# A change to a kernel

A Trainium2 kernel in Tile. Each change is traced through the code before it is run; then its result is given, and at the end why.

## The inputs

From the reference program:

~~~python
D_MODEL = 1024
BATCH = 1
SEQ = 1024
DEPTH = 1
CHUNK = 64
LEFT_CHUNKS = 8
BAND = (LEFT_CHUNKS + 1) * CHUNK
ATT_HEADS = 8
ATT_HEAD_DIM = 64
ATT_WIDTH = ATT_HEADS * ATT_HEAD_DIM
MAX_REL_DIST = 128
SGU_CHUNK = 128
SGU_GROUPS = 4
SGU_WIDTH = 512
SGU_GROUP_DIM = SGU_WIDTH // SGU_GROUPS
N_BRANCHES = 2
IN_WIDTH = 3 * ATT_WIDTH + 2 * SGU_WIDTH + N_BRANCHES * D_MODEL
D_FF = -(-(8 * D_MODEL) // (3 * 256)) * 256
EPS = 1e-6
kernel_name = "hybrid_chunk_attn_sgu_block"
_first_inputs = setup_inputs
_narrow_inputs = setup_inputs
~~~

The reference program's inputs, by name, type and shape:

~~~text
x: float32 [1, 1024, 1024]
norm_mix: float32 [1, 1024]
w_in: float32 [1, 1024, 4608]
att_rel_bias: float32 [1, 8, 257]
sgu_norm_gain: float32 [1, 512]
sgu_norm_bias: float32 [1, 512]
sgu_w: float32 [1, 4, 128, 128]
sgu_b: float32 [1, 4, 128]
w_br_att: float32 [1, 512, 1024]
w_br_sgu: float32 [1, 512, 1024]
b_gate: float32 [1, 2, 1024]
w_out: float32 [1, 1024, 1024]
norm_ffn: float32 [1, 1024]
w_ffn_in: float32 [1, 1024, 5632]
w_ffn_out: float32 [1, 2816, 1024]
norm_final: float32 [1024]
~~~

## The kernel

This version passes the check below.

~~~python
from contextlib import ExitStack
import numpy as np
import concourse.bass as bass
import concourse.tile as tile
from concourse import mybir
from concourse._compat import with_exitstack
from concourse.masks import make_identity
F32 = mybir.dt.float32
F32R = mybir.dt.float32r
AF = mybir.ActivationFunctionType
OP = mybir.AluOpType
P = 128
D = 1024
S = 1024
KB = D // P
HALF = 512
NT = S // P
HEADS = 8
DH = 64
PAIRS = HEADS // 2
BANDT = 5
GROUPS = 4
DFF = 2816
FB = DFF // P
CHUNKS = ((0, 8), (8, 16), (16, 22))
EPS = 1e-6
NEG = -1e30
GELU_A = 0.044715
GELU_C = 0.7978845608028654
@with_exitstack
def encoder_block(ctx: ExitStack, tc: tile.TileContext, xT, w_in, w_v, w_vs, w_att, w_sgu, w_out,
                  w_ffn_in, w_ffn_out, rel, sgu_wT, sgu_rows, sgu_b, vecs, out):
    nc = tc.nc
    PSUM = bass.MemoryType.PSUM
    const = ctx.enter_context(tc.tile_pool(name="const", bufs=1))
    slots = ctx.enter_context(tc.tile_pool(name="slots", bufs=43))
    wpool = ctx.enter_context(tc.tile_pool(name="wpool", bufs=3))
    tmps = ctx.enter_context(tc.tile_pool(name="tmps", bufs=7))
    small = ctx.enter_context(tc.tile_pool(name="small", bufs=4))
    ps_d = ctx.enter_context(tc.tile_pool(name="ps_d", bufs=3, space=PSUM))
    ps_w = ctx.enter_context(tc.tile_pool(name="ps_w", bufs=1, space=PSUM))
    ctx.enter_context(tc.manual_schedule())
    def slot(name, shape=(P, S), dt=F32):
        return slots.tile(list(shape), dt, name=name, tag="slot")
    def tmp(name, shape=(P, HALF), dt=F32):
        return tmps.tile(list(shape), dt, name=name, tag="tmp")
    def dense_ps(name):
        return ps_d.tile([P, HALF], F32, name=name, tag="dense")
    def wide_ps(name, tag, shape=(P, S)):
        return ps_w.tile(list(shape), F32, name=name, tag=tag)
    units = []
    def block(name, src, cols, keep=None):
        units.append(dict(name=name, src=src, cols=cols, keep=keep))
        return units[-1]
    state = {"dma": 0, "split": 0}
    def dma_to(n):
        while state["dma"] < min(n, len(units)):
            u = units[state["dma"]]
            u["raw"] = wpool.tile([P, u["cols"]], F32, name=u["name"] + "_raw", tag="raw", bufs=2)
            nc.sync.dma_start(u["raw"], u["src"])
            state["dma"] += 1
    def split_to(n):
        while state["split"] < min(n, len(units)):
            u = units[state["split"]]
            dma_to(state["split"] + 1)
            for part in ("hi", "lo"):
                if u["keep"]:
                    u[part] = slot(u["name"] + part, (P, u["cols"]), F32R)
                else:
                    u[part] = wpool.tile([P, u["cols"]], F32R, name=u["name"] + part, tag=part)
            nc.scalar.copy(u["hi"], u["raw"])
            nc.gpsimd.tensor_tensor(out=u["lo"], in0=u["raw"], in1=u["hi"].bitcast(F32), op=OP.subtract)
            state["split"] += 1
    def begin(u):
        n = units.index(u)
        split_to(n + 1)
        dma_to(n + 4)
        split_to(n + 3)
    def split(dst, src, lo_engine=None):
        hi, lo = dst
        nc.scalar.copy(hi, src)
        (lo_engine or nc.gpsimd).tensor_tensor(out=lo, in0=src, in1=hi.bitcast(F32), op=OP.subtract)
    def passes(u, k, rhs):
        hi, lo = rhs
        wh, wl = u["hi"][:, k * P:(k + 1) * P], u["lo"][:, k * P:(k + 1) * P]
        return ((wh, hi), (wh, lo), (wl, hi))
    def half_unit(u, rhs, half, ps):
        kc = len(rhs)
        s = slice(half * HALF, (half + 1) * HALF)
        for k in range(kc):
            for i, (w, x) in enumerate(passes(u, k, rhs[k])):
                nc.tensor.matmul(ps, w, x[:, s], start=k == 0 and i == 0, stop=k == kc - 1 and i == 2)
                yield
    def dense(u, rhs, evac):
        begin(u)
        for half in range(2):
            ps = dense_ps(f"{u['name']}_{half}")
            yield from half_unit(u, rhs, half, ps)
            evac(half, slice(half * HALF, (half + 1) * HALF), ps)
    def drain(*gens):
        for g in gens:
            for _ in g:
                pass
    qw, kw, uw = {}, {}, {}
    for j in range(PAIRS):
        qw[j] = block(f"wq{j}", w_in[j], D)
        kw[j] = block(f"wk{j}", w_in[4 + j], D)
        if j == 0:
            vw = [block(f"wv{i}", w_v[i], D, keep=True) for i in range(4)]
    vsw = [block(f"wvs{i}", w_vs[i], D, keep=True) for i in range(4)]
    for g in range(GROUPS):
        uw[g] = block(f"wu{g}", w_in[8 + g], D)
    gw = {}
    bw = {}
    for b, wb in enumerate((w_att, w_sgu)):
        for j in range(KB):
            gw[b, j] = block(f"wg{b}_{j}", w_in[12 + 8 * b + j], D)
            bw[b, j] = block(f"wb{b}_{j}", wb[j], HALF)
    ow = [block(f"wo{j}", w_out[j], D) for j in range(KB)]
    fg, fu, fo = {}, {}, {}
    for c, (c0, c1) in enumerate(CHUNKS):
        for f in range(c0, c1):
            fg[f] = block(f"fg{f}", w_ffn_in[f], D)
            fu[f] = block(f"fu{f}", w_ffn_in[FB + f], D)
        for j in range(KB):
            fo[c, j] = block(f"fo{c}_{j}", w_ffn_out[c][j], (c1 - c0) * P, keep=c == len(CHUNKS) - 1)
    vec = const.tile([P, 40], F32, name="vec")
    nc.sync.dma_start(vec, vecs)
    g_mix, g_ffn, g_fin, b_gate = vec[:, 0:8], vec[:, 8:16], vec[:, 16:24], vec[:, 24:40]
    ident = const.tile([P, P], F32, name="ident")
    make_identity(nc, ident)
    ones = const.tile([P, 1], F32, name="ones")
    nc.gpsimd.memset(ones, 1.0)
    minus_half = const.tile([P, NT], F32, name="minus_half")
    nc.gpsimd.memset(minus_half, -0.5)
    def inverse_rms(name, ss, n):
        a = small.tile([P, n], F32, name=name + "_a", tag="rms_a")
        y = small.tile([P, n], F32, name=name + "_y", tag="rms_y")
        t = small.tile([P, n], F32, name=name + "_t", tag="rms_t")
        nc.vector.tensor_scalar(a, ss, 1.0 / D, EPS, op0=OP.mult, op1=OP.add)
        return newton(y, a, t)
    def newton(y, a, t):
        nc.gpsimd.tensor_tensor(out=y, in0=a, in1=minus_half[:, :a.shape[1]], op=OP.pow)
        nc.vector.tensor_tensor(out=t, in0=y, in1=y, op=OP.mult)
        nc.vector.tensor_tensor(out=t, in0=t, in1=a, op=OP.mult)
        nc.vector.tensor_scalar(t, t, -0.5, 1.5, op0=OP.mult, op1=OP.add)
        nc.vector.tensor_tensor(out=y, in0=y, in1=t, op=OP.mult)
        return y
    def sum_features(name, acc, n, tag="v"):
        ps = wide_ps(name, tag, (P, HALF if tag == "v" else S))
        for i in range(n):
            nc.tensor.matmul(ps[:, i:i + 1], acc[:, i * P:(i + 1) * P], ones, start=True, stop=True)
        return ps[:, :n]
    def spread(name, cols, dst, n, tag="t"):
        ps = wide_ps(name, tag)
        for i in range(n):
            nc.tensor.transpose(ps[:, i * P:(i + 1) * P], cols[:, i:i + 1].to_broadcast([P, P]), ident)
        nc.scalar.copy(dst, ps[:, :n * P])
    dma_to(2)
    xg = []
    acc = slot("acc")
    for k in range(KB):
        xk = slot(f"x{k}")
        nc.sync.dma_start(xk, xT[k * P:(k + 1) * P, :])
        hi, lo = slot(f"xh{k}", dt=F32R), slot(f"xl{k}", dt=F32R)
        nc.scalar.activation(hi, xk, AF.Copy, scale=g_mix[:, k:k + 1])
        nc.vector.scalar_tensor_tensor(lo, xk, g_mix[:, k:k + 1], hi.bitcast(F32), op0=OP.mult, op1=OP.subtract)
        xg.append((hi, lo))
        if k == 0:
            split_to(2)
            nc.scalar.activation(acc, xk, AF.Square)
        else:
            nc.scalar.activation(xk, xk, AF.Square)
            nc.vector.tensor_tensor(out=acc, in0=acc, in1=xk, op=OP.add)
    first = [dense_ps("q0a"), dense_ps("q0b"), dense_ps("k0a"), wide_ps("k0b", "v", (P, HALF))]
    for k in range(KB):
        for i, u in enumerate((qw[0], kw[0])):
            for n, (w, x) in enumerate(passes(u, k, xg[k])):
                for half in range(2):
                    nc.tensor.matmul(first[2 * i + half], w, x[:, half * HALF:(half + 1) * HALF],
                                     start=k == 0 and n == 0, stop=k == KB - 1 and n == 2)
    begin(qw[0])
    begin(kw[0])
    def project(ps, pieces, t):
        for k in range(KB):
            u, i = pieces[k // 2], k % 2
            wh, wl = (u[part][:, i * HALF:(i + 1) * HALF] for part in ("hi", "lo"))
            hi, lo = (x[:, t * P:(t + 1) * P] for x in xg[k])
            for n, (a, b) in enumerate(((hi, wh), (hi, wl), (lo, wh))):
                nc.tensor.matmul(ps, a, b, start=k == 0 and n == 0, stop=k == KB - 1 and n == 2)
                yield
    dma_to(6)
    split_to(6)
    v = [slot(f"v{i}", (P, 2, HALF)) for i in range(NT // 2)]
    rstd = slot("rstd")
    rstd_tok = None
    def head_operands(j):
        return {n: (slot(f"{n}h{j}", dt=F32R), slot(f"{n}l{j}", dt=F32R)) for n in "qk"}
    def head_evac(n, dst, scale):
        def evac(half, s, ps):
            t = tmp(f"{n}t")
            nc.vector.scalar_tensor_tensor(t, ps, scale, rstd[:, s], op0=OP.mult, op1=OP.mult)
            split([d[:, s] for d in dst], t)
        return evac
    qk = {0: head_operands(0)}
    for i in range(NT // 2):
        ps = wide_ps(f"v{i}", "st"[i % 2], (P, 2, HALF))
        for n in range(2):
            drain(project(ps[:, n], vw, 2 * i + n))
            if i == 0 and n == 0:
                rstd_tok = inverse_rms("rms1", sum_features("ss1", acc, NT, "t"), NT)
                keep_tok = const.tile([P, NT], F32, name="rstd_tok")
                nc.vector.tensor_copy(keep_tok, rstd_tok)
                rstd_tok = keep_tok
        if i == 0:
            spread("bc1", rstd_tok, rstd, NT)
            for n, scale, tiles in (("q", DH ** -0.5, first[:2]), ("k", 1.0, first[2:])):
                for half in range(2):
                    head_evac(n, qk[0][n], scale)(half, slice(half * HALF, (half + 1) * HALF), tiles[half])
        for n in range(2):
            t = 2 * i + n
            nc.scalar.activation(v[i][:, n], ps[:, n], AF.Copy, scale=rstd_tok[:, t:t + 1])
    att = [slot(f"att{i}", (P, 2, HALF)) for i in range(NT // 2)]
    biases = {}
    def load_bias(h):
        b = slot(f"bias{h}", (P, BANDT * P))
        nc.sync.dma_start(b[:, 3 * P:], rel[h])
        nc.gpsimd.tensor_copy(b[:, :3 * P], b[:, 3 * P:3 * P + 1].to_broadcast([P, 3 * P]))
        nc.gpsimd.memset(b[DH:, :64], NEG)
        nc.gpsimd.memset(b[:DH, BANDT * P - 64:], NEG)
        biases[h] = b
    steps = [(h, t) for h in range(HEADS) for t in range(NT)]
    live = {}
    def scores(i):
        h, t = steps[i]
        nb = min(t + 1, BANDT)
        w = nb * P
        k0 = (t + 1) * P - w
        r = slice((h % 2) * DH, (h % 2) * DH + DH)
        ops = qk[h // 2]
        parts = 2 if nb == BANDT else 1
        c = w // parts
        ps = wide_ps(f"s{i}", "s", (P, 2, HALF))
        for a in range(parts):
            qs, ks = slice(t * P, (t + 1) * P), slice(k0 + a * c, k0 + (a + 1) * c)
            for n, (x, y) in enumerate(((0, 0), (0, 1), (1, 0))):
                nc.tensor.matmul(ps[:, a, :c], ops["q"][x][r, qs], ops["k"][y][r, ks], start=n == 0, stop=n == 2)
        p = slot(f"p{i}", (P, BANDT * P))
        low = small.tile([P, 1], F32, name=f"low{i}", tag="low")
        tot = small.tile([P, 1], F32, name=f"tot{i}", tag="tot")
        inv = small.tile([P, 1], F32, name=f"inv{i}", tag="inv")
        bias = biases[h][:, BANDT * P - w:]
        nc.vector.tensor_tensor_reduce(
            out=p[:, :w].rearrange("p (a c) -> p a c", a=parts), in0=ps[:, :parts, :c],
            in1=bias.rearrange("p (a c) -> p a c", a=parts), scale=-1.0, scalar=3e38,
            op0=OP.add, op1=OP.min, accum_out=low)
        live[i] = dict(p=p, low=low, tot=tot, inv=inv, nb=nb)
    def exponents(i):
        e = live[i]
        w = e["nb"] * P
        nc.scalar.activation(e["p"][:, :w], e["p"][:, :w], AF.Exp, bias=e["low"], scale=-1.0, accum_out=e["tot"])
        nc.vector.reciprocal(e["inv"], e["tot"])
    def turn(i):
        e = live[i]
        ps = wide_ps(f"t{i}", "t")
        for b in range(e["nb"]):
            nc.tensor.transpose(ps[:, b * P:(b + 1) * P], e["p"][:, b * P:(b + 1) * P], ident)
        e["pt"] = slot(f"pt{i}", (P, BANDT * P))
        nc.scalar.copy(e["pt"][:, :e["nb"] * P], ps[:, :e["nb"] * P])
    def values(i):
        h, t = steps[i]
        e = live.pop(i)
        ps = wide_ps(f"o{i}", "v", (P, HALF))[:, :DH]
        nb = e["nb"]
        for b in range(nb):
            kt = t - nb + 1 + b
            nc.tensor.matmul(ps, e["pt"][:, b * P:(b + 1) * P], v[kt // 2][:, kt % 2, h * DH:(h + 1) * DH],
                             start=b == 0, stop=b == nb - 1)
        nc.vector.tensor_scalar(att[t // 2][:, t % 2, h * DH:(h + 1) * DH], ps, e["inv"], None, op0=OP.mult)
    def project_pair(j):
        qk[j] = head_operands(j)
        yield from dense(qw[j], xg, head_evac("q", qk[j]["q"], DH ** -0.5))
        yield from dense(kw[j], xg, head_evac("k", qk[j]["k"], 1.0))
    def take(gen, n):
        for _ in range(n):
            if next(gen, 0) == 0:
                return
    load_bias(0)
    filler = iter(())
    for i in range(len(steps) + 2):
        if i < len(steps):
            h, t = steps[i]
            if t == 0 and h % 2 == 0:
                drain(filler)
                filler = project_pair(h // 2 + 1) if h // 2 + 1 < PAIRS else iter(())
            if t == 4 and h + 1 < HEADS:
                load_bias(h + 1)
            scores(i)
        take(filler, 3)
        if 1 <= i <= len(steps):
            turn(i - 1)
        if i < len(steps):
            exponents(i)
        take(filler, 3)
        if i >= 2:
            values(i - 2)
    split_to(units.index(vsw[-1]) + 1)
    rows = slot("rows", (P, 2, HALF))
    nc.sync.dma_start(rows, sgu_rows.partition_broadcast(P))
    mix = slot("mix", (P, 2, GROUPS, P))
    nc.sync.dma_start(mix[:, 0], sgu_wT)
    nc.sync.dma_start(mix[:, 1], sgu_b.partition_broadcast(P))
    for g in range(GROUPS):
        nc.gpsimd.affine_select(out=mix[:, 0, g], in_=mix[:, 0, g], pattern=[[1, P]], compare_op=OP.is_ge,
                                fill=0.0, base=0, channel_multiplier=-1)
    def twice_gelu(dst, x):
        a = tmp("gelu")
        nc.scalar.activation(a, x, AF.Square)
        nc.vector.tensor_scalar(a, a, GELU_A, 1.0, op0=OP.mult, op1=OP.add)
        nc.gpsimd.tensor_tensor(out=a, in0=a, in1=x, op=OP.mult)
        nc.scalar.activation(a, a, AF.Tanh, scale=GELU_C)
        nc.vector.scalar_tensor_tensor(dst, a, 1.0, x, op0=OP.add, op1=OP.mult)
    vh = [slot(f"vh{i}", (P, 2, HALF)) for i in range(NT // 2)]
    for t in range(NT):
        ps = dense_ps(f"vs{t}")
        drain(project(ps, vsw, t))
        x = tmp("vsx")
        nc.scalar.activation(x, ps, AF.Copy, scale=rstd_tok[:, t:t + 1])
        y = vh[t // 2][:, t % 2]
        twice_gelu(y, x)
        stats = small.tile([P, 6], F32, name=f"stats{t}", tag="stats")
        agg = small.tile([P, 2], F32, name=f"agg{t}", tag="agg")
        nc.vector.bn_stats(stats, y)
        nc.vector.bn_aggr(agg, stats)
        a, r, s = (small.tile([P, 1], F32, name=f"ln{n}{t}", tag=f"ln{n}") for n in "ars")
        nc.vector.tensor_scalar(a, agg[:, 1:2], 0.25, EPS, op0=OP.mult, op1=OP.add)
        newton(r, a, s)
        nc.vector.tensor_scalar(r, r, 0.5, None, op0=OP.mult)
        nc.vector.tensor_scalar(y, y, agg[:, 0:1], r, op0=OP.subtract, op1=OP.mult)
        nc.gpsimd.tensor_tensor(out=y, in0=y, in1=rows[:, 0], op=OP.mult)
        nc.gpsimd.tensor_tensor(out=y, in0=y, in1=rows[:, 1], op=OP.add)
    attT = []
    for j in range(PAIRS):
        pair = (slot(f"ah{j}", dt=F32R), slot(f"al{j}", dt=F32R))
        ps = wide_ps(f"at{j}", "st"[j % 2])
        for t in range(NT):
            nc.tensor.transpose(ps[:, t * P:(t + 1) * P], att[t // 2][:, t % 2, j * P:(j + 1) * P], ident)
        split(pair, ps, nc.vector)
        attT.append(pair)
    sgu = []
    def u_evac(g, pair):
        gu = {}
        def evac(half, s, ps):
            x = tmp("ux")
            nc.vector.tensor_tensor(out=x, in0=ps, in1=rstd[:, s], op=OP.mult)
            gu[half] = tmp("gu")
            twice_gelu(gu[half], x)
            if half == 0:
                return
            mp = wide_ps(f"mix{g}", "st"[g % 2], (P, NT, P))
            for t in range(NT):
                nc.tensor.matmul(mp[:, t], vh[t // 2][:, t % 2, g * P:(g + 1) * P], mix[:, 0, g], start=True, stop=True)
            for hf in range(2):
                m = tmp("mixed")
                nc.vector.tensor_tensor(out=m.rearrange("p (n t) -> p n t", n=4), in0=mp[:, 4 * hf:4 * hf + 4],
                                        in1=mix[:, 1, g][:, None, :].to_broadcast([P, 4, P]), op=OP.add)
                nc.vector.scalar_tensor_tensor(m, m, 0.5, gu[hf], op0=OP.mult, op1=OP.mult)
                split([d[:, hf * HALF:(hf + 1) * HALF] for d in pair], m)
        return evac
    for g in range(GROUPS):
        pair = (slot(f"sh{g}", dt=F32R), slot(f"sl{g}", dt=F32R))
        drain(dense(uw[g], xg, u_evac(g, pair)))
        sgu.append(pair)
    m0, merged = [], []
    def gate_evac(b, j, gate):
        def evac(half, s, ps):
            gate[half] = tmp("gate")
            nc.vector.tensor_tensor(out=gate[half], in0=ps, in1=rstd[:, s], op=OP.mult)
            nc.scalar.activation(gate[half], gate[half], AF.Sigmoid, bias=b_gate[:, 8 * b + j:8 * b + j + 1])
        return evac
    def branch_evac(b, j, gate):
        def evac(half, s, ps):
            if b == 0:
                nc.vector.tensor_tensor(out=m0[j][:, s], in0=ps, in1=gate[half], op=OP.mult)
                return
            m = tmp("merged")
            nc.vector.tensor_tensor(out=m, in0=ps, in1=gate[half], op=OP.mult)
            nc.gpsimd.tensor_tensor(out=m, in0=m, in1=m0[j][:, s], op=OP.add)
            split([d[:, s] for d in merged[j]], m, nc.vector)
        return evac
    for b, rhs in enumerate((attT, sgu)):
        for j in range(KB):
            if b == 0:
                m0.append(slot(f"m0_{j}"))
            else:
                merged.append((slot(f"mh{j}", dt=F32R), slot(f"ml{j}", dt=F32R)))
            gate = {}
            drain(dense(gw[b, j], xg, gate_evac(b, j, gate)),
                  dense(bw[b, j], rhs, branch_evac(b, j, gate)))
    acc = slot("acc2")
    h, hg = [], []
    def add_squares(j, s):
        if j == 0:
            nc.scalar.activation(acc[:, s], h[j][:, s], AF.Square)
            return
        q = tmp("sq")
        nc.scalar.activation(q, h[j][:, s], AF.Square)
        nc.gpsimd.tensor_tensor(out=acc[:, s], in0=acc[:, s], in1=q, op=OP.add)
    def out_evac(j):
        def evac(half, s, ps):
            x = h[j][:, s]
            nc.vector.tensor_tensor(out=x, in0=x, in1=ps, op=OP.add)
            hi, lo = (d[:, s] for d in hg[j])
            nc.scalar.activation(hi, x, AF.Copy, scale=g_ffn[:, j:j + 1])
            nc.vector.scalar_tensor_tensor(lo, x, g_ffn[:, j:j + 1], hi.bitcast(F32), op0=OP.mult, op1=OP.subtract)
            add_squares(j, s)
        return evac
    def residual(j):
        if j < KB:
            h.append(slot(f"h{j}"))
            nc.sync.dma_start(h[j], xT[j * P:(j + 1) * P, :])
    residual(0)
    for j in range(KB):
        residual(j + 1)
        hg.append((slot(f"hh{j}", dt=F32R), slot(f"hl{j}", dt=F32R)))
        drain(dense(ow[j], merged, out_evac(j)))
    rstd = slot("rstd2")
    first_ffn = dense(fg[0], hg, None)
    def silu_evac(keep):
        def evac(half, s, ps):
            t = tmp("g")
            nc.vector.tensor_tensor(out=t, in0=ps, in1=rstd[:, s], op=OP.mult)
            nc.scalar.activation(t, t, AF.Silu)
            nc.gpsimd.tensor_tensor(out=t, in0=t, in1=rstd[:, s], op=OP.mult)
            keep[half] = t
        return evac
    def act_evac(keep, pair):
        def evac(half, s, ps):
            t = keep[half]
            nc.vector.tensor_tensor(out=t, in0=ps, in1=t, op=OP.mult)
            split([d[:, s] for d in pair], t, nc.vector)
        return evac
    def ffn_in(f, act, evac=None):
        keep = {}
        pair = (slot(f"fh{f}", dt=F32R), slot(f"fl{f}", dt=F32R))
        act.append(pair)
        yield from dense(fg[f], hg, silu_evac(keep) if evac is None else evac(silu_evac(keep)))
        yield from dense(fu[f], hg, act_evac(keep, pair))
    def with_norm(inner):
        held = []
        def evac(half, s, ps):
            held.append((half, s, ps))
            if half == 1:
                cols = inverse_rms("rms2", sum_features("ss2", acc, NT), NT)
                spread("bc2", cols, rstd, NT)
                for a in held:
                    inner(*a)
        return evac
    def fo_evac(j):
        def evac(half, s, ps):
            nc.vector.tensor_tensor(out=h[j][:, s], in0=h[j][:, s], in1=ps, op=OP.add)
        return evac
    for c, (c0, c1) in enumerate(CHUNKS):
        act = []
        for f in range(c0, c1):
            drain(ffn_in(f, act, with_norm if f == 0 else None))
        if c + 1 < len(CHUNKS):
            for j in range(KB):
                drain(dense(fo[c, j], act, fo_evac(j)))
    c = len(CHUNKS) - 1
    acc = slot("acc3")
    rstd = slot("rstd3")
    for half in range(2):
        s = slice(half * HALF, (half + 1) * HALF)
        for j in range(KB):
            if half == 0:
                begin(fo[c, j])
            ps = dense_ps(f"last{half}_{j}")
            drain(half_unit(fo[c, j], act, half, ps))
            fo_evac(j)(half, s, ps)
            add_squares(j, s)
            nc.gpsimd.tensor_scalar(h[j][:, s], h[j][:, s], g_fin[:, j:j + 1], None, op0=OP.mult)
        n = HALF // P
        cols = inverse_rms(f"rms3_{half}", sum_features(f"ss3_{half}", acc[:, s], n), n)
        spread(f"bc3_{half}", cols, rstd[:, s], n)
        for j in range(KB):
            nc.vector.tensor_tensor(out=h[j][:, s], in0=h[j][:, s], in1=rstd[:, s], op=OP.mult)
            nc.sync.dma_start(out[j * P:(j + 1) * P, s], h[j][:, s])
def _blocks(w):
    k, n = w.shape[0] // P, w.shape[1] // P
    return np.ascontiguousarray(w.reshape(k, P, n, P).transpose(2, 1, 0, 3).reshape(n, P, k * P))
def _pieces(w):
    return np.ascontiguousarray(w.reshape(4, 2, P, HALF).transpose(0, 2, 1, 3).reshape(4, P, 2 * HALF))
def kernel(**inputs):
    import concourse.bacc as _bacc
    from concourse.bass_utils import run_bass_kernel_spmd as _run
    a = {n: np.asarray(v) for n, v in inputs.items()}
    w_in = a["w_in"][0]
    far = np.clip(P + np.arange(P)[:, None] - np.arange(2 * P)[None, :], -P, P) + P
    w2 = a["w_ffn_out"][0]
    arrays = {
        "xT": a["x"][0].T,
        "w_in": _blocks(np.concatenate([w_in[:, :1024], w_in[:, 1536:2048], w_in[:, 2560:]], axis=1)),
        "w_v": _pieces(w_in[:, 1024:1536]),
        "w_vs": _pieces(w_in[:, 2048:2560]),
        "w_att": _blocks(a["w_br_att"][0]),
        "w_sgu": _blocks(a["w_br_sgu"][0]),
        "w_out": _blocks(a["w_out"][0]),
        "w_ffn_in": _blocks(a["w_ffn_in"][0]),
        "w_ffn_out0": _blocks(w2[CHUNKS[0][0] * P:CHUNKS[0][1] * P]),
        "w_ffn_out1": _blocks(w2[CHUNKS[1][0] * P:CHUNKS[1][1] * P]),
        "w_ffn_out2": _blocks(w2[CHUNKS[2][0] * P:CHUNKS[2][1] * P]),
        "rel": a["att_rel_bias"][0][:, far],
        "sgu_wT": a["sgu_w"][0].transpose(2, 0, 1),
        "sgu_rows": np.concatenate([a["sgu_norm_gain"], a["sgu_norm_bias"]], axis=0),
        "sgu_b": a["sgu_b"][0],
        "vecs": np.concatenate([a["norm_mix"][0].reshape(KB, P).T, a["norm_ffn"][0].reshape(KB, P).T,
                                a["norm_final"].reshape(KB, P).T, a["b_gate"][0].reshape(2 * KB, P).T], axis=1),
    }
    arrays = {f"in_{n}": np.ascontiguousarray(v) for n, v in arrays.items()}
    nc = _bacc.Bacc("TRN2", target_bir_lowering=False, num_devices=1, dynamic_dma_scratch_size=1024)
    aps = {n[3:]: nc.dram_tensor(n, v.shape, mybir.dt.from_np(v.dtype), kind="ExternalInput").ap()
           for n, v in arrays.items()}
    aps["w_ffn_out"] = [aps.pop(f"w_ffn_out{i}") for i in range(len(CHUNKS))]
    out = nc.dram_tensor("out", (D, S), F32, kind="ExternalOutput").ap()
    with tile.TileContext(nc) as tc:
        encoder_block(tc, out=out, **aps)
    r = _run(nc, [arrays], core_ids=[0])
    return np.ascontiguousarray(np.asarray(r.results[0]["out"]).T)[None]
~~~

## The check

Each version is built for the chip and then run in the instruction-level simulator with its race detector on. The run must end, and the outputs must be finite and agree with the reference within bounds. A version can fail by a data race, a semaphore race, a deadlock, NaN or inf, wrong values, a read of memory that it has not written, or a refusal by the build. The simulator fills memory that was never written with NaN and refuses most reads of bytes that still belong to an earlier tile. Tile gives a tile its slot at its first write; tiles of one tag take their slots in the order in which the code first writes them, while other ready work may be reordered; a deadlock over slots is found when the kernel is built.

## Change 1, to the kernel above

~~~diff
--- before.py
+++ after.py
@@ -33,15 +33,15 @@
     nc = tc.nc
     PSUM = bass.MemoryType.PSUM
     const = ctx.enter_context(tc.tile_pool(name="const", bufs=1))
-    slots = ctx.enter_context(tc.tile_pool(name="slots", bufs=43))
-    wpool = ctx.enter_context(tc.tile_pool(name="wpool", bufs=3))
+    slots = ctx.enter_context(tc.tile_pool(name="slots", bufs=39))
+    wpool = ctx.enter_context(tc.tile_pool(name="wpool", bufs=2))
     tmps = ctx.enter_context(tc.tile_pool(name="tmps", bufs=7))
     small = ctx.enter_context(tc.tile_pool(name="small", bufs=4))
     ps_d = ctx.enter_context(tc.tile_pool(name="ps_d", bufs=3, space=PSUM))
     ps_w = ctx.enter_context(tc.tile_pool(name="ps_w", bufs=1, space=PSUM))
     ctx.enter_context(tc.manual_schedule())
-    def slot(name, shape=(P, S), dt=F32):
-        return slots.tile(list(shape), dt, name=name, tag="slot")
+    def slot(name, shape=(P, S), dt=F32, pool=slots):
+        return pool.tile(list(shape), dt, name=name, tag="slot")
     def tmp(name, shape=(P, HALF), dt=F32):
         return tmps.tile(list(shape), dt, name=name, tag="tmp")
     def dense_ps(name):
@@ -56,7 +56,7 @@
     def dma_to(n):
         while state["dma"] < min(n, len(units)):
             u = units[state["dma"]]
-            u["raw"] = wpool.tile([P, u["cols"]], F32, name=u["name"] + "_raw", tag="raw", bufs=2)
+            u["raw"] = wpool.tile([P, u["cols"]], F32, name=u["name"] + "_raw", tag="raw")
             nc.sync.dma_start(u["raw"], u["src"])
             state["dma"] += 1
     def split_to(n):
@@ -74,8 +74,8 @@
     def begin(u):
         n = units.index(u)
         split_to(n + 1)
-        dma_to(n + 4)
-        split_to(n + 3)
+        dma_to(n + 3)
+        split_to(n + 2)
     def split(dst, src, lo_engine=None):
         hi, lo = dst
         nc.scalar.copy(hi, src)
@@ -107,9 +107,9 @@
         kw[j] = block(f"wk{j}", w_in[4 + j], D)
         if j == 0:
             vw = [block(f"wv{i}", w_v[i], D, keep=True) for i in range(4)]
-    vsw = [block(f"wvs{i}", w_vs[i], D, keep=True) for i in range(4)]
     for g in range(GROUPS):
         uw[g] = block(f"wu{g}", w_in[8 + g], D)
+    vsw = [block(f"wvs{i}", w_vs[i], D, keep=True) for i in range(4)]
     gw = {}
     bw = {}
     for b, wb in enumerate((w_att, w_sgu)):
@@ -191,16 +191,30 @@
                 yield
     dma_to(6)
     split_to(6)
-    v = [slot(f"v{i}", (P, 2, HALF)) for i in range(NT // 2)]
+    v = [(slot(f"vh{i}", (P, 2, HALF), F32R), slot(f"vl{i}", (P, 2, HALF), F32R)) for i in range(NT // 2)]
     rstd = slot("rstd")
-    rstd_tok = None
+    rstd_tok = const.tile([P, NT], F32, name="rstd_tok")
     def head_operands(j):
-        return {n: (slot(f"{n}h{j}", dt=F32R), slot(f"{n}l{j}", dt=F32R)) for n in "qk"}
-    def head_evac(n, dst, scale):
-        def evac(half, s, ps):
-            t = tmp(f"{n}t")
-            nc.vector.scalar_tensor_tensor(t, ps, scale, rstd[:, s], op0=OP.mult, op1=OP.mult)
-            split([d[:, s] for d in dst], t)
+        return {n: slot(f"{n}{j}", dt=F32R) for n in ("qa", "qb", "ka", "kb", "kl")}
+    def q_evac(o):
+        def evac(half, s, ps):
+            t = tmp("qt")
+            nc.vector.scalar_tensor_tensor(t, ps, DH ** -0.5, rstd[:, s], op0=OP.mult, op1=OP.mult)
+            nc.scalar.copy(o["qa"][:DH, s], t[:DH])
+            nc.scalar.copy(o["qb"][DH:, s], t[DH:])
+            nc.vector.tensor_tensor(out=o["qa"][DH:, s], in0=t[:DH], in1=o["qa"][:DH, s].bitcast(F32), op=OP.subtract)
+            nc.vector.tensor_tensor(out=o["qb"][:DH, s], in0=t[DH:], in1=o["qb"][DH:, s].bitcast(F32), op=OP.subtract)
+        return evac
+    def k_evac(o):
+        def evac(half, s, ps):
+            t = tmp("kt")
+            nc.vector.tensor_tensor(out=t, in0=ps, in1=rstd[:, s], op=OP.mult)
+            nc.scalar.copy(o["ka"][:DH, s], t[:DH])
+            nc.scalar.copy(o["kb"][DH:, s], t[DH:])
+            nc.vector.tensor_copy(o["ka"][DH:, s], o["ka"][:DH, s].bitcast(F32))
+            nc.vector.tensor_copy(o["kb"][:DH, s], o["kb"][DH:, s].bitcast(F32))
+            for n, r in (("ka", slice(0, DH)), ("kb", slice(DH, P))):
+                nc.gpsimd.tensor_tensor(out=o["kl"][r, s], in0=t[r], in1=o[n][r, s].bitcast(F32), op=OP.subtract)
         return evac
     qk = {0: head_operands(0)}
     for i in range(NT // 2):
@@ -208,26 +222,27 @@
         for n in range(2):
             drain(project(ps[:, n], vw, 2 * i + n))
             if i == 0 and n == 0:
-                rstd_tok = inverse_rms("rms1", sum_features("ss1", acc, NT, "t"), NT)
-                keep_tok = const.tile([P, NT], F32, name="rstd_tok")
-                nc.vector.tensor_copy(keep_tok, rstd_tok)
-                rstd_tok = keep_tok
+                nc.vector.tensor_copy(rstd_tok, inverse_rms("rms1", sum_features("ss1", acc, NT, "t"), NT))
         if i == 0:
             spread("bc1", rstd_tok, rstd, NT)
-            for n, scale, tiles in (("q", DH ** -0.5, first[:2]), ("k", 1.0, first[2:])):
+            for evac, tiles in ((q_evac(qk[0]), first[:2]), (k_evac(qk[0]), first[2:])):
                 for half in range(2):
-                    head_evac(n, qk[0][n], scale)(half, slice(half * HALF, (half + 1) * HALF), tiles[half])
+                    evac(half, slice(half * HALF, (half + 1) * HALF), tiles[half])
         for n in range(2):
             t = 2 * i + n
-            nc.scalar.activation(v[i][:, n], ps[:, n], AF.Copy, scale=rstd_tok[:, t:t + 1])
-    att = [slot(f"att{i}", (P, 2, HALF)) for i in range(NT // 2)]
+            hi, lo = (x[:, n] for x in v[i])
+            nc.scalar.activation(hi, ps[:, n], AF.Copy, scale=rstd_tok[:, t:t + 1])
+            nc.vector.scalar_tensor_tensor(lo, ps[:, n], rstd_tok[:, t:t + 1], hi.bitcast(F32),
+                                           op0=OP.mult, op1=OP.subtract)
+    att = [slot(f"att{j}") for j in range(PAIRS)]
     biases = {}
+    band = BANDT * P
     def load_bias(h):
-        b = slot(f"bias{h}", (P, BANDT * P))
+        b = apool.tile([P, band], F32, name=f"bias{h}", tag="bias")
         nc.sync.dma_start(b[:, 3 * P:], rel[h])
         nc.gpsimd.tensor_copy(b[:, :3 * P], b[:, 3 * P:3 * P + 1].to_broadcast([P, 3 * P]))
         nc.gpsimd.memset(b[DH:, :64], NEG)
-        nc.gpsimd.memset(b[:DH, BANDT * P - 64:], NEG)
+        nc.gpsimd.memset(b[:DH, band - 64:], NEG)
         biases[h] = b
     steps = [(h, t) for h in range(HEADS) for t in range(NT)]
     live = {}
@@ -236,83 +251,57 @@
         nb = min(t + 1, BANDT)
         w = nb * P
         k0 = (t + 1) * P - w
-        r = slice((h % 2) * DH, (h % 2) * DH + DH)
-        ops = qk[h // 2]
+        o = qk[h // 2]
+        q, k, r = ((o["qa"], o["ka"], slice(0, DH)), (o["qb"], o["kb"], slice(DH, P)))[h % 2]
         parts = 2 if nb == BANDT else 1
         c = w // parts
         ps = wide_ps(f"s{i}", "s", (P, 2, HALF))
+        qs = slice(t * P, (t + 1) * P)
         for a in range(parts):
-            qs, ks = slice(t * P, (t + 1) * P), slice(k0 + a * c, k0 + (a + 1) * c)
-            for n, (x, y) in enumerate(((0, 0), (0, 1), (1, 0))):
-                nc.tensor.matmul(ps[:, a, :c], ops["q"][x][r, qs], ops["k"][y][r, ks], start=n == 0, stop=n == 2)
-        p = slot(f"p{i}", (P, BANDT * P))
-        low = small.tile([P, 1], F32, name=f"low{i}", tag="low")
-        tot = small.tile([P, 1], F32, name=f"tot{i}", tag="tot")
-        inv = small.tile([P, 1], F32, name=f"inv{i}", tag="inv")
-        bias = biases[h][:, BANDT * P - w:]
+            ks = slice(k0 + a * c, k0 + (a + 1) * c)
+            nc.tensor.matmul(ps[:, a, :c], q[:, qs], k[:, ks], start=True, stop=False)
+            nc.tensor.matmul(ps[:, a, :c], q[r, qs], o["kl"][r, ks], start=False, stop=True)
+        p = apool.tile([P, band], F32, name=f"p{i}", tag="p")
+        low, tot, inv = (small.tile([P, 1], F32, name=f"{n}{i}", tag=n) for n in ("low", "tot", "inv"))
+        bias = biases[h][:, band - w:]
         nc.vector.tensor_tensor_reduce(
             out=p[:, :w].rearrange("p (a c) -> p a c", a=parts), in0=ps[:, :parts, :c],
             in1=bias.rearrange("p (a c) -> p a c", a=parts), scale=-1.0, scalar=3e38,
             op0=OP.add, op1=OP.min, accum_out=low)
-        live[i] = dict(p=p, low=low, tot=tot, inv=inv, nb=nb)
+        live[i] = dict(p=p[:, :w], low=low, tot=tot, inv=inv, nb=nb)
     def exponents(i):
         e = live[i]
-        w = e["nb"] * P
-        nc.scalar.activation(e["p"][:, :w], e["p"][:, :w], AF.Exp, bias=e["low"], scale=-1.0, accum_out=e["tot"])
+        nc.scalar.activation(e["p"], e["p"], AF.Exp, bias=e["low"], scale=-1.0, accum_out=e["tot"])
         nc.vector.reciprocal(e["inv"], e["tot"])
+        nc.vector.tensor_scalar(e["p"], e["p"], e["inv"], None, op0=OP.mult)
     def turn(i):
         e = live[i]
         ps = wide_ps(f"t{i}", "t")
         for b in range(e["nb"]):
             nc.tensor.transpose(ps[:, b * P:(b + 1) * P], e["p"][:, b * P:(b + 1) * P], ident)
-        e["pt"] = slot(f"pt{i}", (P, BANDT * P))
-        nc.scalar.copy(e["pt"][:, :e["nb"] * P], ps[:, :e["nb"] * P])
+        w = e["nb"] * P
+        hi, lo = (apool.tile([P, band], F32R, name=f"pt{n}{i}", tag=f"pt{n}") for n in "hl")
+        nc.scalar.copy(hi[:, :w], ps[:, :w])
+        nc.vector.tensor_tensor(out=lo[:, :w], in0=ps[:, :w], in1=hi[:, :w].bitcast(F32), op=OP.subtract)
+        e["pt"] = (hi, lo)
     def values(i):
         h, t = steps[i]
         e = live.pop(i)
-        ps = wide_ps(f"o{i}", "v", (P, HALF))[:, :DH]
+        hi, lo = e["pt"]
+        ps = wide_ps(f"o{i}", "v", (P, HALF))[:DH, :P]
         nb = e["nb"]
         for b in range(nb):
             kt = t - nb + 1 + b
-            nc.tensor.matmul(ps, e["pt"][:, b * P:(b + 1) * P], v[kt // 2][:, kt % 2, h * DH:(h + 1) * DH],
-                             start=b == 0, stop=b == nb - 1)
-        nc.vector.tensor_scalar(att[t // 2][:, t % 2, h * DH:(h + 1) * DH], ps, e["inv"], None, op0=OP.mult)
+            vh, vl = (x[:, kt % 2, h * DH:(h + 1) * DH] for x in v[kt // 2])
+            bs = slice(b * P, (b + 1) * P)
+            for n, (x, y) in enumerate(((vh, hi), (vh, lo), (vl, hi))):
+                nc.tensor.matmul(ps, x, y[:, bs], start=b == 0 and n == 0, stop=b == nb - 1 and n == 2)
+        r = slice((h % 2) * DH, (h % 2) * DH + DH)
+        nc.vector.tensor_copy(att[h // 2][r, t * P:(t + 1) * P], ps)
     def project_pair(j):
         qk[j] = head_operands(j)
-        yield from dense(qw[j], xg, head_evac("q", qk[j]["q"], DH ** -0.5))
-        yield from dense(kw[j], xg, head_evac("k", qk[j]["k"], 1.0))
-    def take(gen, n):
-        for _ in range(n):
-            if next(gen, 0) == 0:
-                return
-    load_bias(0)
-    filler = iter(())
-    for i in range(len(steps) + 2):
-        if i < len(steps):
-            h, t = steps[i]
-            if t == 0 and h % 2 == 0:
-                drain(filler)
-                filler = project_pair(h // 2 + 1) if h // 2 + 1 < PAIRS else iter(())
-            if t == 4 and h + 1 < HEADS:
-                load_bias(h + 1)
-            scores(i)
-        take(filler, 3)
-        if 1 <= i <= len(steps):
-            turn(i - 1)
-        if i < len(steps):
-            exponents(i)
-        take(filler, 3)
-        if i >= 2:
-            values(i - 2)
-    split_to(units.index(vsw[-1]) + 1)
-    rows = slot("rows", (P, 2, HALF))
-    nc.sync.dma_start(rows, sgu_rows.partition_broadcast(P))
-    mix = slot("mix", (P, 2, GROUPS, P))
-    nc.sync.dma_start(mix[:, 0], sgu_wT)
-    nc.sync.dma_start(mix[:, 1], sgu_b.partition_broadcast(P))
-    for g in range(GROUPS):
-        nc.gpsimd.affine_select(out=mix[:, 0, g], in_=mix[:, 0, g], pattern=[[1, P]], compare_op=OP.is_ge,
-                                fill=0.0, base=0, channel_multiplier=-1)
+        yield from dense(qw[j], xg, q_evac(qk[j]))
+        yield from dense(kw[j], xg, k_evac(qk[j]))
     def twice_gelu(dst, x):
         a = tmp("gelu")
         nc.scalar.activation(a, x, AF.Square)
@@ -320,7 +309,56 @@
         nc.gpsimd.tensor_tensor(out=a, in0=a, in1=x, op=OP.mult)
         nc.scalar.activation(a, a, AF.Tanh, scale=GELU_C)
         nc.vector.scalar_tensor_tensor(dst, a, 1.0, x, op0=OP.add, op1=OP.mult)
-    vh = [slot(f"vh{i}", (P, 2, HALF)) for i in range(NT // 2)]
+    gu = []
+    def project_u(g):
+        gu.append(slot(f"gu{g}"))
+        def evac(half, s, ps):
+            x = tmp("ux")
+            nc.vector.tensor_tensor(out=x, in0=ps, in1=rstd[:, s], op=OP.mult)
+            twice_gelu(gu[g][:, s], x)
+        yield from dense(uw[g], xg, evac)
+    def take(gen, n):
+        for _ in range(n):
+            if next(gen, 0) == 0:
+                return
+    with tc.tile_pool(name="apool", bufs=2) as apool:
+        load_bias(0)
+        filler = iter(())
+        for i in range(len(steps) + 2):
+            if i < len(steps):
+                h, t = steps[i]
+                if t == 0 and h % 2 == 0:
+                    drain(filler)
+                    j = h // 2 + 1
+                    filler = project_pair(j) if j < PAIRS else (x for g in range(GROUPS - 1) for x in project_u(g))
+                    share = 3 if j < PAIRS else 5
+                if t == 4 and h + 1 < HEADS:
+                    load_bias(h + 1)
+                scores(i)
+            take(filler, share)
+            if 1 <= i <= len(steps):
+                turn(i - 1)
+            if i < len(steps):
+                exponents(i)
+            take(filler, share)
+            if i >= 2:
+                values(i - 2)
+        drain(filler)
+    late = ctx.enter_context(tc.tile_pool(name="late", bufs=6))
+    drain(project_u(GROUPS - 1))
+    split_to(units.index(vsw[-1]) + 1)
+    rows = slot("rows", (P, 2, HALF), pool=late)
+    nc.sync.dma_start(rows, sgu_rows.partition_broadcast(P))
+    mix = slot("mix", (P, 2, GROUPS, P), pool=late)
+    nc.sync.dma_start(mix[:, 0], sgu_wT)
+    nc.sync.dma_start(mix[:, 1], sgu_b.partition_broadcast(P))
+    for g in range(GROUPS):
+        nc.gpsimd.affine_select(out=mix[:, 0, g], in_=mix[:, 0, g], pattern=[[1, P]], compare_op=OP.is_ge,
+                                fill=0.0, base=0, channel_multiplier=-1)
+    attT = []
+    for j in range(PAIRS):
+        attT.append((slot(f"ah{j}", dt=F32R, pool=late), slot(f"al{j}", dt=F32R)))
+    vh = [slot(f"vs{i}", (P, 2, HALF)) for i in range(NT // 2)]
     for t in range(NT):
         ps = dense_ps(f"vs{t}")
         drain(project(ps, vsw, t))
@@ -339,38 +377,22 @@
         nc.vector.tensor_scalar(y, y, agg[:, 0:1], r, op0=OP.subtract, op1=OP.mult)
         nc.gpsimd.tensor_tensor(out=y, in0=y, in1=rows[:, 0], op=OP.mult)
         nc.gpsimd.tensor_tensor(out=y, in0=y, in1=rows[:, 1], op=OP.add)
-    attT = []
-    for j in range(PAIRS):
-        pair = (slot(f"ah{j}", dt=F32R), slot(f"al{j}", dt=F32R))
-        ps = wide_ps(f"at{j}", "st"[j % 2])
+        if t % 2:
+            split(attT[t // 2], att[t // 2], nc.vector)
+    sgu = []
+    def mix_positions(g):
+        pair = (slot(f"sh{g}", dt=F32R), slot(f"sl{g}", dt=F32R))
+        sgu.append(pair)
+        mp = wide_ps(f"mix{g}", "st"[g % 2], (P, NT, P))
         for t in range(NT):
-            nc.tensor.transpose(ps[:, t * P:(t + 1) * P], att[t // 2][:, t % 2, j * P:(j + 1) * P], ident)
-        split(pair, ps, nc.vector)
-        attT.append(pair)
-    sgu = []
-    def u_evac(g, pair):
-        gu = {}
-        def evac(half, s, ps):
-            x = tmp("ux")
-            nc.vector.tensor_tensor(out=x, in0=ps, in1=rstd[:, s], op=OP.mult)
-            gu[half] = tmp("gu")
-            twice_gelu(gu[half], x)
-            if half == 0:
-                return
-            mp = wide_ps(f"mix{g}", "st"[g % 2], (P, NT, P))
-            for t in range(NT):
-                nc.tensor.matmul(mp[:, t], vh[t // 2][:, t % 2, g * P:(g + 1) * P], mix[:, 0, g], start=True, stop=True)
-            for hf in range(2):
-                m = tmp("mixed")
-                nc.vector.tensor_tensor(out=m.rearrange("p (n t) -> p n t", n=4), in0=mp[:, 4 * hf:4 * hf + 4],
-                                        in1=mix[:, 1, g][:, None, :].to_broadcast([P, 4, P]), op=OP.add)
-                nc.vector.scalar_tensor_tensor(m, m, 0.5, gu[hf], op0=OP.mult, op1=OP.mult)
-                split([d[:, hf * HALF:(hf + 1) * HALF] for d in pair], m)
-        return evac
-    for g in range(GROUPS):
-        pair = (slot(f"sh{g}", dt=F32R), slot(f"sl{g}", dt=F32R))
-        drain(dense(uw[g], xg, u_evac(g, pair)))
-        sgu.append(pair)
+            nc.tensor.matmul(mp[:, t], vh[t // 2][:, t % 2, g * P:(g + 1) * P], mix[:, 0, g], start=True, stop=True)
+        for half in range(2):
+            s = slice(half * HALF, (half + 1) * HALF)
+            m = tmp("mixed")
+            nc.vector.tensor_tensor(out=m.rearrange("p (n t) -> p n t", n=4), in0=mp[:, 4 * half:4 * half + 4],
+                                    in1=mix[:, 1, g][:, None, :].to_broadcast([P, 4, P]), op=OP.add)
+            nc.vector.scalar_tensor_tensor(m, m, 0.5, gu[g][:, s], op0=OP.mult, op1=OP.mult)
+            split([d[:, s] for d in pair], m)
     m0, merged = [], []
     def gate_evac(b, j, gate):
         def evac(half, s, ps):
@@ -397,7 +419,9 @@
             gate = {}
             drain(dense(gw[b, j], xg, gate_evac(b, j, gate)),
                   dense(bw[b, j], rhs, branch_evac(b, j, gate)))
-    acc = slot("acc2")
+            if b == 0 and j < GROUPS:
+                mix_positions(j)
+    acc = slot("acc2", pool=late)
     h, hg = [], []
     def add_squares(j, s):
         if j == 0:
@@ -417,14 +441,14 @@
         return evac
     def residual(j):
         if j < KB:
-            h.append(slot(f"h{j}"))
+            h.append(slot(f"h{j}", pool=late if j < 4 else slots))
             nc.sync.dma_start(h[j], xT[j * P:(j + 1) * P, :])
     residual(0)
     for j in range(KB):
         residual(j + 1)
         hg.append((slot(f"hh{j}", dt=F32R), slot(f"hl{j}", dt=F32R)))
         drain(dense(ow[j], merged, out_evac(j)))
-    rstd = slot("rstd2")
+    rstd = slot("rstd2", pool=late)
     first_ffn = dense(fg[0], hg, None)
     def silu_evac(keep):
         def evac(half, s, ps):
~~~

### Trace

1. The hunks, in order.
 - Pools: `slots` bufs 43 to 39, `wpool` 3 to 2, and `slot()` gains `pool=`.
 - `raw` takes the pool's 2 bufs. `begin` runs `dma_to(n + 3)` and `split_to(n + 2)`.
 - `vsw` units move behind `uw`.
 - `v` becomes hi/lo F32R pairs (8 slots). `rstd_tok` becomes a const tile.
 - `head_operands` gives five tiles, with new `q_evac` and `k_evac`.
 - `att` becomes four feature-major tiles. Bias, p and pt move to `apool`.
 - Scores take two matmuls. p is normalised before the transposes. Values are computed transposed.
 - `project_u` fills the last pair's steps. A `late` pool (6 bufs) holds rows, mix and the `ah` tiles, then acc2, h0 to h3 and rstd2.
 - `attT` is split inside the vs loop. `mix_positions` runs inside the b = 0 gate loop.

2. Space. Before: 43 × 4096 for slots plus 8 × 4096 for wpool, 51 units. After: 39 + 6 + 6 (late) is again 51 units. `apool` has four tags × 2 × 2560 = 20480 bytes and closes before `late` (24576) opens. The other pools are unchanged apart from the same 32-byte rstd_tok, so the total does not grow.

3. Weight rotation. Steady state at `begin(n)`: splits reach n+1, then raw n+2 needs raw n's split, which is already written, and hi n+1 needs the matmuls of n-1, already written. The start differs: after `begin(kw[0])` the counts are dma 4, split 3. `dma_to(6)` then writes raw 4 (raw 2 is split) and raw 5, which needs raw 3's split, written afterwards by `split_to(6)`. Does this cycle? Raw 5 waits on the sync queue; the split of unit 3 runs on scalar and gpsimd from data already requested. Neither needs raw 5, so it closes as other ready work.

4. Score operands. For an even head, `qa` holds qh in 0:64 and ql in 64:128, and `ka` holds kh twice. The K = 128 matmul gives qh·kh + ql·kh; the second adds qh·kl on `r`. Odd heads mirror this with `qb`, `kb` and rows 64:128. All halves are written: qa[:DH], qb[DH:], ka[:DH] and kb[DH:] by scalar, the others by vector, and both halves of `kl` by gpsimd. Each vector subtract has two SBUF inputs starting at the same partition (0 or 64), so the Trainium skill's two-quadrant hang for VectorE does not arise. Gpsimd reads only SBUF here. `start=True` then `start=False` in one bank is one group; the parts use separate banks.

5. Values. Out is [64, 128], stationary v [128, 64], moving pt [128, 128]; three passes per block, start on the first and stop on the last. The copy goes to `att[h // 2][r, ...]`. Heads 2j and 2j+1 fill rows 0:64 and 64:128, which is the old transposed layout. `inv` is applied to p before the transposes, so the layout change loses nothing.

6. `apool` rotation. p(i) is written in `scores(i)`; p(i-2) was last read in `turn(i-2)` during trip i-1. pt(i-1) is written while pt(i-2) awaits `values(i-2)`: two bufs suffice. Bias h+1 loads at t = 4 of head h, after head h-1's scores. `apool` is bound before the functions that use it are called.

7. Slots through the projections. xg 16, vw 8, acc 1, rstd 1, qk0 5 is 31; acc leaves after `sum_features`, leaving 30; v brings 38. vw leaves: 30. Attention: xg 16 + v 8 + rstd 1 + two pairs 10 + att up to 3 = 38 for j = 3. Last pair: 16 + 8 + 1 + 5 + 4 + 3 gu = 37. These fit.

8. Slots in the vs loop: 16 + 1 + att 4 + gu 4 + wvs 8 = 33. Each vs adds one, and each `al` replaces an att after its split; the peak is 37. `late` holds rows, mix and four `ah`, six exactly. For b = 0: 16 + 1 + gu 4 + vs 4 + al 4 = 29; at j = 3, four m0 and eight sh/sl with three gu gone give 38, then 33, then 37 with the last m0. It fits.

9. Slots for b = 1. `m0_{j}` and `merged` use the default pool. al leaves after b = 0. Held throughout: xg 16 (until gate 7), rstd 1, sh/sl 8, together 25. Before trip j: m0 has 8 - j, merged 2j.
 - j = 0: 33, and 35 within the trip.
 - j = 4: 37 before, 39 within, exactly full.
 - j = 5: 25 + 3 + 10 = 38 before; `mh5` makes 39; `ml5` would be the 40th.
 - j = 7 would need 25 + 1 + 16 = 42. The old pool had 43, so this same loop fitted there.
 Six `late` buffers stand free here, but these lines do not ask for them.

10. Can `ml5` get a slot? The first to leave is `m0_5`, whose last reader is the gpsimd add of half 1. That add reads `m`, written by the vector multiply of half 1. `ml5`'s first write is the vector subtract of half 0 (`split(..., nc.vector)`), written earlier on the same engine. With `tc.manual_schedule()` keeping that written order, the multiply stands behind the subtract, the subtract waits for a slot, and the slot waits for the multiply: a cycle.

11. Could moving ready work ahead break it? If the half 1 multiply passes the subtract, `m0_5` leaves and `ml5` enters. At j = 6, `mh6` needs m0_6, and `ml6` needs gate 7 to finish so that xg leaves. Temporaries held would be two merged6, two gate7 and two merged7: six of seven. So a scheduler free to reorder vector work could get through; the printed lines do not fix how far `manual_schedule` permits this.

12. Later phases. Output: merged 16 + hg 16 + h4 to h7 4 = 36. FFN: hg 16 + h 4 + act 16 = 36, and the last chunk stays below that. `late` takes acc2, h0 to h3 and rstd2, six.

13. Forecast. The arithmetic, operands and space close. The only fault found is step 9's demand for 40 to 42 slots from a pool of 39, with the release behind the blocked write on VectorE. A slot deadlock found at the build is the likeliest result; reordering of ready vector work is the one way past it.

Verdict before the run: it deadlocks (chance of passing: 33 in 100).

### Result

The version deadlocked.

~~~text
DeadlockException: Deadlock detected!
Tile ml5_5379 (needed by I-5465, InstTensorTensor from kernel.py::82) is waiting for a slot of tag 'slot' of pool 'slots' (bufs=39); all of that tag's slots are held by m0_5_4557, m0_6_4654, m0_7_4751, mh0_4848, mh1_4954, mh2_5060, mh3_5166, mh4_5272, mh5_5378, ml0_4849, ml1_4955, ml2_5061, ml3_5167, ml4_5273, rstd_297, sh0_4085, sh1_4203, sh2_4321, sh3_4439, sl0_4086, sl1_4204, sl2_4322, sl3_4440, xh0_96, xh1_111, xh2_119, xh3_127, xh4_135, xh5_143, xh6_151, xh7_159, xl0_97, xl1_112, xl2_120, xl3_128, xl4_136, xl5_144, xl6_152, xl7_160.
Tile wb1_7_raw_5548 (needed by I-5549, InstDMACopy from kernel.py::60) is waiting for a slot of tag 'raw' of pool 'wpool' (bufs=2); all of that tag's slots are held by wb1_6_raw_5442, wg1_7_raw_5486.
If the tiles on a line above must be live at the same time, raise bufs= for their tag or give some of them another tag.
  line 550, in kernel: with tile.TileContext(nc) as tc:
~~~

## Trying a fix

Steps 9 and 10 found it: `ml5` would be tile 40 of 39 in `slots`, behind `m0_5`, `m0_6` and `m0_7`. Trip 6 needs 41, so a repair that keeps the 39 buffers and the written order can take two tiles out; `late` has two free buffers once `rows` and `mix` are read.

~~~diff
--- before.py
+++ after.py
@@ -414,5 +414,5 @@
         for j in range(KB):
             if b == 0:
-                m0.append(slot(f"m0_{j}"))
+                m0.append(slot(f"m0_{j}", pool=late if j >= 6 else slots))
             else:
                 merged.append((slot(f"mh{j}", dt=F32R), slot(f"ml{j}", dt=F32R)))
~~~

With `m0_6` and `m0_7` in `late`, trip 5 peaks at 38 and trip 6 at 39, exactly full; gate 7 then releases the sixteen `xg` tiles. `late` holds four `ah` plus these two in the first branch, again six, and both leave before `acc2`, `h0` to `h3` and `rstd2` need all six. The new risk is that `late` is full too. Wrong values hidden by the deadlock remain possible, though steps 4 and 5 hold. Chance of passing: 87 in 100.

The patched version passed the check.

The run confirms that two fewer tiles in `slots` let the build order the kernel and that the outputs agree; the patched version was not run on a chip. The patch cures the fault for the check and keeps the smaller pool. It leaves no slack: both pools fill to their limit, and `m0_6` and `m0_7` now share buffers with `rows`, `mix` and the later tiles of `late`. Raising `slots` to 41 with the other pools unchanged would not fit: 53 × 4096 bytes for `slots`, `wpool` and `late` plus 7 × 2048 for `tmps` is 231424 bytes, above the 229376 (224 KiB) of a partition.

## Why change 1 failed

The rule that decides the case comes from the message and from Tile's slot handling: a slot is taken at the first write, so a blocked write needs a holder whose last use does not stand behind that write. The build found no such holder here. With 43 buffers the same loop fitted, since its peak is 41, and no write there had to wait for an `m0` tile to leave. The second line of the message, about the tag `raw`, is likely a consequence.

On a chip. The build stops while the instructions are being ordered, so no program exists and nothing reaches a chip.

The trace in hindsight. The forecast of a deadlock was right, and steps 9 and 10 decided it.

Step 9 is false in "j = 7 would need 25 + 1 + 16 = 42". `mh7` is first written in the branch evacuation, after gate 7's matmuls have read `xg` and its evacuations have read `rstd` for the last time, so 8 + 1 + 16 = 25 are live there. The peak is 41, at j = 6 (25 + 2 + 14). Step 13 repeats it in "40 to 42 slots"; the range is 40 to 41. The patched version bears this out: with two tiles moved, j = 6 needs all 39 slots, and it passed.

Step 11 left open whether VectorE work could move ahead; the result settles that the build found no such way out.

To carry over. When a change shrinks a slot pool, recount every later loop that still draws on the shrunken tag, trip by trip. Where the count passes `bufs`, check whether every release that could serve it depends on the blocked first write, for instance through the data or, under `tc.manual_schedule()`, through work queued behind that write on its engine.
